# A change to a kernel

A Trainium2 kernel in raw Bass. Each change is traced through the code before it is run; then its result is given, and at the end why.

## The inputs

From the reference program:

~~~python
D_MODEL = 1024
BATCH = 1
SEQ = 512
DEPTH = 1
CHUNK = 64
EPS = 1e-6
POOL_WINDOWS = (2, 4, 8, 16)
POOL_WIDTH = D_MODEL
POOL_GROUP = POOL_WIDTH // len(POOL_WINDOWS)
LRU_WIDTH = D_MODEL
LRU_BLOCKS = 16
LRU_BLOCK = LRU_WIDTH // LRU_BLOCKS
CONV_WIDTH = 4
LRU_C = 8.0
SB_HEADS = 8
SB_HEAD_DIM = 128
SB_WIDTH = SB_HEADS * SB_HEAD_DIM
Q_BLOCK = 128
N_BRANCH = 3
IN_COLS = POOL_WIDTH + LRU_WIDTH + 3 * SB_WIDTH + N_BRANCH * D_MODEL
D_FF = ((8 * D_MODEL + 3 * 256 - 1) // (3 * 256)) * 256
DEPTH_2 = 2
HEAD_DIM = 64
MOBA_HEADS = 8
MOBA_BLOCK = 256
MOBA_TOPK = 3
MOBA_QCHUNK = 16
DIFF_HEADS = 4
DIFF_HEAD_DIM = 64
DIL_HEADS = 8
DIL_CONFIGS = ((128, 1), (512, 4), (2048, 16))
DIL_BLOCK = 128
MLA_HEADS = 4
MLA_Q_RANK = 256
MLA_KV_RANK = 128
MLA_NOPE_DIM = 128
MLA_ROPE_DIM = 64
MLA_V_DIM = 128
ROPE_THETA = 10000.0
REL_BUCKETS = 32
REL_MAX_DIST = 1024
N_BIAS_HEADS = MOBA_HEADS + DIFF_HEADS + DIL_HEADS
D_FF_2 = 2816
CONV_WIDTH_2 = 3
NEG = -1e30
def setup_inputs(seed=0):
    out = dict(first_inputs(seed))
    for name, value in second_inputs(seed + 1).items():
        if name != "x":
            out[name + "_2"] = value
    return out
def setup_inputs(seed=0):
    import zlib
    import numpy as np
    out = dict(_drawn_inputs(seed))
    spreads = {}
    factors = {'norm_mix': 3.035,
     'b_gate': 8.0,
     'b_rg': 8.0,
     'b_ig': 8.0,
     'q_norm': 8.0,
     'k_norm': 8.0,
     'norm_ffn': 3.776,
     'even_norm1_2': 4.173,
     'diff_subln_2': 5.131,
     'odd_norm1_2': 8.0,
     'mla_q_norm_2': 8.0,
     'mla_kv_norm_2': 8.0,
     'ffn_norm_2': 3.43,
     'ffn_conv_b_2': 4.972}
    for name, (base, spread) in spreads.items():
        noise = np.random.default_rng([zlib.crc32(name.encode()), seed]).standard_normal(out[name].shape)
        drawn = base * np.exp(spread * noise) if base else spread * noise
        out[name] = __import__('jax').numpy.asarray(drawn.astype(out[name].dtype))
    for name, factor in factors.items():
        out[name] = (out[name] * factor).astype(out[name].dtype)
    return out
~~~

## The kernel

This version passes the check below. Parts that the changes do not touch are left out, as marked.

~~~python
from contextlib import ExitStack
import math
import numpy as np
import concourse.bass as bass
from concourse import mybir
F32 = mybir.dt.float32
F32R = mybir.dt.float32r
ALU = mybir.AluOpType
ACT = mybir.ActivationFunctionType
AX = mybir.AxisListType
P = 128
S = 512
D = 1024
KT = D // P
NB = S // P
FF = 2816
FT = FF // P
HALF = FT // 2
EPS = 1e-6
CHUNK = KT * 2 * P
# ... lines 21 to 48 left out
UNITS = [(kind, n, u) for kind, pairs in (("diff", 4), ("moba", 4), ("dil", 4), ("mla", 2)) for n in range(pairs)
         for u in range(2)]
MOBA, DIL, MLA = 8, 16, 24
HEADS = MOBA // 2
FIRST = 4
STACKED = range(FIRST, len(UNITS))
def score_at(g, b):
# ... lines 56 to 64 stand in the diff
    SPARE[_use] = len(SPARE)
SPARE_BANK = {use: (7, 2)[n % 2] for use, n in SPARE.items()}
SCORES = ((0, 0), (1, 0), (0, P), (3, 0))
# ... lines 68 to 77 left out
TURN_BANK = (3, 0, 1, 6)
# ... lines 79 to 89 left out
def program(nc, wmain, wdown, xin, cols_in, mats_in, rg_in, rope_in, onehot_in, add_in, rel_in, lam_in, out, table):
# ... lines 91 to 103 left out
    xh = place("x_high", [P, KT, S], F32R)
    xl = place("x_low", [P, KT, S], F32R)
    cols = place("columns", [P, NCOL])
    mats = place("matrices", [P, 8, P])
    ones, ident, negtri, negones, negmask, mask01, small_rot, pick = (mats[:, j, :] for j in range(8))
# ... lines 109 to 112 left out
    gs = place("gate_scaled", [P, 2, S])
# ... lines 114 to 119 left out
        return place(name, shape, dt, at=arena + int(tile * T))
# ... lines 121 to 123 left out
    vt = over("v_tokens", [P, NB, D], 16)
# ... lines 125 to 135 left out
    both = over("both_parts", [P, 16], 42.25, F32R)
# ... lines 137 to 147 left out
    yt = over("y_tokens", [P, NB, D], 24)
    tq = over("probs", [P, NB, S], 32)
    pts = over("probs_t", [P, 2, S], 36)
# ... lines 151 to 163 left out
    YT = {("eout", 0): 4, ("eout", 1): 0, ("oout", 0): 0, ("oout", 1): 4}
# ... lines 165 to 174 left out
    rs = small[:, 8:16].rearrange("p (u q) -> p u q", u=2)
    rd = small[:, 16:24].rearrange("p (u q) -> p u q", u=2)
# ... lines 177 to 188 left out
    with ExitStack() as ctx:
        names = {}
        def sem(name):
            if name not in names:
                names[name] = ctx.enter_context(nc.semaphore(name))
            return names[name]
        bank = [ctx.enter_context(nc.psum_tensor(f"bank{b}", [P, S], F32)) for b in range(8)]
# ... lines 196 to 210 left out
        def repeat(eng, rounds, steps=None, per=0):
# ... lines 212 to 214 left out
            first = steps.n if steps else 0
# ... lines 216 to 230 left out
        def spare_bank(use):
            return bank[SPARE_BANK[use]][:, :]
        def spare_read(use):
            return sem(f"spare_read_{SPARE[use] % 2}")
        def spare_free(eng, *uses):
            for use in uses:
                eng.wait_ge(spare_read(use), SPARE[use] // 2 + 1)
        def score_bank(g, b):
            if g < MOBA:
                return bank[HEAD_SCORES[score_at(g, b) % 3]][:, 0:(b + 1) * P]
            return bank[SCORES[b][0]][:, SCORES[b][1]:SCORES[b][1] + (b + 1) * P]
        def probs(g, b):
            n = (b + 1) * P
# ... lines 244 to 249 stand in the diff
            return qs[:, g % 2, :]
        def stacks(g):
            u = g % 2
            if MOBA - 2 <= g < MOBA:
                return ytr[:, u, 0:S], ytr[:, 2 + u, 0:S], qkr[:, 3 + 4 * u, :]
            swapped = (tmpa_r if g >= DIL else gs_r)[:, 1, :] if u == 0 else tmpa_r[:, 0, :]
            return qs_r[:, u, :], gs_r[:, 0, :] if g >= MLA else tmpb_r[:, u, :], swapped
# ... lines 257 to 274 left out
        def _(sp_):
# ... lines 276 to 289 left out
            first, second = slice(0, CHUNK // 2), slice(CHUNK // 2, CHUNK)
# ... lines 291 to 314 left out
        def _(pe):
# ... lines 316 to 327 left out
            def acts(h, l, first=0, kts=KT):
                return [(h[:, first + k, :], l[:, first + k, :]) for k in range(kts)]
# ... lines 330 to 344 left out
            def both_columns(c, x, read, target, ready, x_ready, at, n):
                for j in range(2):
                    pe.wait_ge(sem(read), at + j + 1)
                for k in range(KT):
# ... lines 349 to 351 left out
                    for j in range(2):
                        last = products(bank[target + j][:, :], weights(c, j)[k:k + 1], x[k:k + 1],
                                        start=k == 0, stop=k == KT - 1)
                        if k == KT - 1:
                            last.then_inc(sem(ready), 1)
            def feature_major(name, chunks, x, ready, read, free_after, x_ready, norm=None, first=0):
# ... lines 358 to 361 left out
                def tiles(i, n, c, j):
                    pe.wait_ge(sem(read), i * 4 + (2 * n + j + 1))
                    products(bank[first + 2 * c + j][:, :], weights(c, j), x,
                             arrive=None if j else (i * 2, n0 + n, 2)).then_inc(sem(ready), 1)
# ... lines 366 to 374 left out
            def token_major(name, chunks, x, ready, read, free_after, behind_first=None):
# ... lines 376 to 379 left out
                for i in repeat(pe, chunks // 2):
                    for c in range(2):
                        w = [(wh[:, c, k * S:(k + 1) * S], wl[:, c, k * S:(k + 1) * S]) for k in range(KT // 2)]
                        for b in range(NB):
# ... lines 384 to 388 left out
                                            start=c == 0, stop=c == 1, arrive=None if b else (i * 2, n0 + c, 1))
                            if c == 1 or b == NB - 1:
# ... lines 391 to 397 stand in the diff
                if free:
                    pe.wait_ge(sem(free[0]), free[1])
                credit(read0, 2)
                credit(read1, 2)
                n0 = BASE[name]
                def part(i, n, c, x, read, x_ready=None):
                    if x_ready:
                        both_columns(c, x, read, 2 * c, ready, x_ready, at, n0 + 2 * n + c)
                        return
                    for j in range(2):
                        pe.wait_ge(sem(read), i * 2 + (at + 2 * n + j + 1))
                        products(bank[2 * c + j][:, :], weights(c, j), x,
                                 arrive=None if j else (i * 2, n0 + 2 * n + c, 2)).then_inc(sem(ready), 1)
                part(0, 0, 0, x0, read0, x0_ready)
                if norm:
                    norm_sum(norm)
                    pe.wait_ge(sem(free[0]), free[1] + 2)
                part(0, 0, 1, x1, read1, x1_ready)
                for i in repeat(pe, chunks // 2 - 1):
                    part(i, 1, 0, x0, read0)
                    part(i, 1, 1, x1, read1)
            def down(name, x, ready, read, free_after, x_ready, n):
# ... lines 420 to 423 left out
                def column(i, j):
                    pe.wait_ge(sem(read), i * 2 + (n * (KT + 2) + j + 1))
                    for c in range(2):
                        pe.wait_ge(sem(x_ready), n * FT + (c + 1) * HALF)
                        products(bank[j][:, :], weights(c, 0, HALF, P), x[c * HALF:(c + 1) * HALF],
                                 start=c == 0, stop=c == 1, arrive=(i * 4, n0 + 2 * j + c, 3))\
                            .then_inc(sem(ready), 1)
# ... lines 431 to 436 left out
            def last_column(chunk0, x, ready, read):
# ... lines 438 to 450 left out
                def spread(h):
# ... lines 452 to 467 left out
            def scores(g, b):
# ... lines 469 to 471 left out
                if b == 0:
                    if g < FIRST:
                        pe.wait_ge(sem("q_staged"), g + 1)
                    else:
                        pe.wait_ge(sem("k_low"), min(g, MLA) - FIRST + 1)
# ... lines 477 to 485 left out
                target = score_bank(g, b)
# ... lines 487 to 497 left out
            def transposes(g, b):
# ... lines 499 to 501 left out
                else:
                    pe.wait_ge(sem("p_ready"), 4 * g + b + 1)
                if 2 * v + b // 2:
                    pe.wait_ge(sem("pt_odd" if b % 2 else "pt_even"), 2 * v + b // 2)
                for k in range(b + 1):
                    last = pe.transpose(bank[4 + b % 2][:, k * P:(k + 1) * P], tq[:, b, k * P:(k + 1) * P], ident)
# ... lines 508 to 519 stand in the diff
                last.then_inc(sem("pv_done"), 1)
            def head_fill(n):
                moba_product(n // 4, 2 * (n % 4))
                moba_product(n // 4, 2 * (n % 4) + 1)
            def head_turn(h):
                target = spare(("eturn", h))
                pe.wait_ge(sem("y_token"), 4 * h + 4)
                turn(target, 4 + h).then_inc(sem("spare_ready"), 1)
# ... lines 528 to 552 left out
            def attend(first, end, values_read=None):
# ... lines 554 to 560 left out
                for g in range(first, end):
                    for b in range(NB):
# ... lines 563 to 565 left out
                        if not values_read or (g, b) != (first, 0):
                            fill(g, b)
                        if b:
                            values(g, b - 1)
                    values(g, NB - 1)
            def spare(use):
# ... lines 572 to 577 stand in the diff
                return last
            def moba_product(t, k):
                target = spare(("mq", t)) if k == 0 else spare_bank(("mq", t))
                if t % 2 == 0 and k % 2 == 0:
                    piece(0, BASE["mq"] + t // 2, k // 2)
                last = products(target, weights(t // 2 % 2, t % 2)[k:k + 1], acts(xh, xl)[k:k + 1], start=k == 0,
                                stop=k == KT - 1)
                if k == KT - 1:
                    last.then_inc(sem("spare_ready"), 1)
# ... lines 587 to 595 left out
            def first_half(name, t, k):
# ... lines 597 to 599 left out
                if k == 3:
                    last.then_inc(sem("spare_ready"), 1)
            def rotate(n):
                pe.wait_ge(sem("roped"), (2, 5, 7)[n])
                pe.matmul(spare(("rot", n)), small_rot, sines[:, n - 1, :] if n else pts[:, 1, :], start=True, stop=True)\
                  .then_inc(sem("spare_ready"), 1)
            def mla_query(j, k):
# ... lines 607 to 611 left out
                if k:
                    last.then_inc(sem("spare_ready"), 1)
            def mla_key(j):
                if j == 0:
                    chunk(0, BASE["mla"] + 1)
                products(spare(("uk", j)), weights(1, j, 1), [(ch[2], cl[2])]).then_inc(sem("spare_ready"), 1)
            def mla_value(b):
                tokens = slice(b * P, (b + 1) * P)
# ... lines 620 to 628 stand in the diff
                elif g == 9 and b < 3:
                    if b != 1:
# ... lines 631 to 636 stand in the diff
                    at = 4 * (g - DIL) + b
                    kind, n, ks = SLOTS[at]
                    if kind == "rot":
                        rotate(n)
                    elif kind == "uq":
# ... lines 642 to 647 left out
                    elif kind == "uv":
                        mla_value(n)
                elif (g, b) == (MLA, 0):
                    token_turn(3)
                else:
# ... lines 653 to 660 stand in the diff
                        for t in (6, 7):
# ... lines 662 to 675 stand in the diff
                pe.wait_ge(sem("qk_square"), 4 * (g + 1))
                for j in range(4):
                    last = pe.matmul(bank[4][32 * j:32 * (j + 1), :], pick[:, 15 - g:47 - g], sq[:, (4 * g + j) % 8, :],
                                     start=g == 0, stop=g == 3, tile_position=(0, 32 * j))
                last.then_inc(sem("qk_sum"), 1)
            mixed = acts(xh, xl)
# ... lines 682 to 807 left out
            def lru_gates(t):
# ... lines 809 to 817 left out
                first = 2 + 4 * (t % 2)
# ... lines 819 to 856 left out
            def pool_product(n, c):
                for g in range(2):
# ... lines 859 to 861 left out
                    for j in range(2):
# ... lines 863 to 866 left out
                        products(bank[2 * g + j][:, :], weights(n % 2, j, 2, at=g * 2 * 2 * P),
                                 acts(yh, yl, f, 2)).then_inc(sem("tile"), 1)
            for n, (kind, m) in enumerate(MIX):
# ... lines 870 to 874 left out
                for t in (2 * m, 2 * m + 1):
# ... lines 876 to 882 left out
                    else:
# ... lines 884 to 886 left out
                            pe.wait_ge(sem("lru_sigmoid"), 2 * KT)
                        if u == KT:
                            pe.wait_ge(sem("hl_ready"), KT)
# ... lines 890 to 896 stand in the diff
                     "f_low", n)
            ffn(0, 1)
            feature_major("eqk", 4, acts(xh, xl), "eqk_ready", "eqk_read", [], ("xl_ready", KT * 2), norm=2,
                          first=2)
            pe.wait_ge(sem("d_read"), 10)
            token_scales(2)
# ... lines 903 to 909 stand in the diff
            pe.wait_ge(sem("d_read"), 20)
            token_scales(4)
# ... lines 912 to 915 left out
                              stop=t != 0).then_inc(sem("c_sum"), 1)
            token_major("ov", 2, acts(xh, xl), "ov_ready", "ov_read", [("oqk_read", 16), ("token_copied", 3)],
# ... lines 918 to 924 stand in the diff
            def low(i, n, c, width=S, pieces=range(PIECES)):
                pool.wait_ge(high_ready, i + (n + 1))
# ... lines 927 to 942 left out
            def query(g):
                kind, n, u = UNITS[g]
                half = slice(64 * u, 64 * u + 64)
                if g >= MOBA:
                    pool.wait_ge(sem("s_ready"), 4 * (g - 1) if g > MOBA + 1 else 24)
# ... lines 948 to 954 left out
                if g >= MOBA:
                    pool.wait_ge(sem("s_read"), 4 * (g - 1) if g > MOBA else 24)
# ... lines 957 to 964 left out
            def key_low(g):
                natural, other = halves(g)
                target, source = stacks(g)[1], stack_sources(g)[1]
# ... lines 968 to 1064 left out
        def _(act):
            step = Steps(act, sem("act_step"))
# ... lines 1067 to 1101 left out
            def ffn(n, v, gain, g0):
# ... lines 1103 to 1107 left out
                        act.wait_ge(sem("f_scaled"), i * 2 + (n * (FT + 2) + j + 3))
# ... lines 1109 to 1122 left out
                        act.wait_ge(sem("f_prod"), i * 2 + (n * (FT + 2) + j + 3))
# ... lines 1124 to 1141 left out
            def exponent(g, b):
                u, n = UNITS[g][2], (b + 1) * P
                act.wait_ge(sem("s_read"), score_at(g, b) + 1)
                act.activation(probs(g, b), probs(g, b), ACT.Exp, bias=nm[:, u, b:b + 1], scale=-1.0,
                               accum_out=rs[:, u, b:b + 1]).then_inc(sem("p_ready"), 1)
            def stack_high(g, part):
                natural, _ = halves(g)
                n = UNITS[g][1]
                if part == 0:
                    if g < MOBA:
                        act.wait_ge(sem("s_ready"), 8 * (g // 2 - 1))
                    elif g < DIL:
                        spare_free(act, ("mq", 2 * n), ("mq", 2 * n + 1))
                        act.wait_ge(sem("s_ready"), max(4 * (g - 1), 24) if g > MOBA + 1 else 24)
# ... lines 1156 to 1159 left out
                elif g > MLA:
                    return
                target, source = stacks(g)[part], stack_sources(g)[part]
                act.activation(target[natural, :], source[natural, :], ACT.Copy).then_inc(sem("stack_high"), 1)
            def copy_even(g, b):
# ... lines 1165 to 1173 stand in the diff
                    if use:
                        act.wait_ge(sem("spare_ready"), SPARE[use] + 1)
                    act.wait_ge(raw_landed[c], 16 * (n // 2 + 1))
                half = act.activation(wh[:, c, part], raw[:, c, part], ACT.Copy)
                if second:
                    half.then_inc(high_ready, 1)
            def head_turn(h):
                act.wait_ge(sem("spare_ready"), SPARE["eturn", h] + 1)
# ... lines 1182 to 1213 left out
                    act.wait_ge(sem("ov_ready"), 5)
# ... lines 1215 to 1229 left out
            def diff_scales(h):
                d = dss[:, 4 * h:4 * h + 4]
                act.wait_ge(sem("y_read"), h + 1)
# ... lines 1233 to 1239 left out
            def diff_normed(h):
                act.wait_ge(sem("diff_scale"), 2 * h + 2)
                for q in range(NB):
                    y = yt[:, q, (4 + h) * P:(5 + h) * P]
                    act.activation(y, y, ACT.Copy, scale=dss[:, 4 * h + q:4 * h + q + 1]).then_inc(sem("y_token"), 1)
            def refilled(g, second):
# ... lines 1246 to 1255 left out
                elif g == 27:
                    spare_refill(("oout", 3), 0, BASE["oout"] + 2, second)
            def turn_high(name, half, t, source):
                act.activation(YS[name, half][0][t], source, ACT.Copy,
                               scale=col("subln" if name == "eout" else "one_scale", YT[name, half] + t))\
                   .then_inc(sem("turn_high"), 1)
# ... lines 1262 to 1273 stand in the diff
                    at = 4 * (g - DIL) + b
                    kind, n, ks = SLOTS[at]
                    if kind == "uq" and n < 4 and 1 in ks:
                        mla_copy(("uq", n), mla_qk[:, n, :], scale=192 ** -0.5)
                    elif kind == "oturn":
                        token_turn(n)
                    elif kind == "uk":
# ... lines 1281 to 1290 stand in the diff
                        act.wait_ge(sem(ready), 4)
                        refill(0, BASE[name] + 4)
                    split_x(v, t, gain, g0, (read, 4))
                act.wait_ge(sem(ready), KT)
                refill(1, BASE[name] + 5)
            def begin(c):
                act.wait_ge(begin_landed[c], 16)
                act.activation(wh[:, c, 0:CHUNK // 2], raw[:, c, 0:CHUNK // 2], ACT.Copy).then_inc(sem("begin_high"), 1)
# ... lines 1299 to 1326 left out
            act.activation(exact[:, :, :], mats[:, 1:5, :], ACT.Copy).then_inc(sem("exact_ready"), 1)
# ... lines 1328 to 1409 left out
            def lru_sigmoids(t):
# ... lines 1411 to 1413 left out
                first = 2 + 4 * (t % 2)
# ... lines 1415 to 1438 left out
            for t in range(KT + 1):
# ... lines 1440 to 1450 left out
                if t:
                    act.wait_ge(sem("p_ready_value"), t)
                    act.activation(yh[:, t - 1, :], tmpb[:, (t - 1) % 2, :], ACT.Copy).then_inc(sem("p_high"), 1)
            act.preload_act_table(ACT.Sigmoid)
            for n, (kind, m) in enumerate(MIX):
# ... lines 1456 to 1474 left out
                for t in (2 * m, 2 * m + 1):
                    if kind == "g0y":
                        act.wait_ge(sem("lru_h"), KT)
                        act.activation(hh[:, t, :], hs[:, t, :], ACT.Copy).then_inc(sem("hh_ready"), 1)
                    if kind == "g1y":
                        act.wait_ge(sem("merged"), 2 * KT + t + 1)
                        act.activation(yh[:, t, :], merged[:, t, :], ACT.Copy).then_inc(sem("yh1_ready"), 1)
            projected_out("out", "out_ready", "out_read", 1, "norm_ffn", 0)
            ffn(0, 1, "even_norm", 0)
            deviation(2)
            refills("eqk", 4, "eqk_ready", 2)
            act.preload_act_table_set("natural_log_exp_and_others")
# ... lines 1487 to 1493 stand in the diff
            act.wait_ge(sem("oqk_read"), 16)
            for t in range(3):
                if t == 2:
                    for g in (DIL, DIL + 1):
# ... lines 1498 to 1505 left out
            for t in range(3):
                act.wait_ge(sem("c_normed"), t + 1)
# ... lines 1508 to 1514 stand in the diff
        def _(dve):
            step = Steps(dve, sem("dve_step"))
            def inverse(v):
                dve.wait_ge(sem("std_ready"), v + 1)
                dve.reciprocal(rstd[:, :], tmpb[:, 1, :]).then_inc(sem("rstd_ready"), 1)
                dve.wait_ge(sem("rstd_ready"), v + 1)
            def norm_last():
# ... lines 1522 to 1529 left out
                def invert(h):
                    pair = slice(2 * h, 2 * h + 2)
                    dve.wait_ge(sem("std_ready"), 7 + h)
                    dve.reciprocal(last_rstd[:, pair], last_std[:, pair]).then_inc(sem("rstd_ready"), 1)
# ... lines 1534 to 1548 left out
            def scaled_copies(name, chunks, ready, read, scale, first=0):
                for i in repeat(dve, chunks // 2):
                    for c in range(2):
                        for j in range(2):
                            dve.wait_ge(sem(ready), i * 4 + (2 * c + j + 1))
# ... lines 1554 to 1599 left out
            def ffn(n, v, gain, g0):
                inverse(v)
                for i in repeat(dve, FT // 2, step, 2 if n else 0):
                    for j in range(2):
                        dve.wait_ge(sem("f_ready"), i * 4 + (n * 2 * FT + j + 1))
                        dve.tensor_tensor(gs[:, j, :] if n else tmpa[:, j, :], bank[j][:, :], rstd[:, :], ALU.mult)\
                           .then_inc(sem("f_scaled"), 1)
                    if n:
                        for j in range(2):
                            k = 3 * (n - 1) * FT
                            dve.wait_ge(sem("f_conv0"), i * 2 + ((n - 1) * FT + j + 1))
# ... lines 1611 to 1616 left out
                    for j in range(2):
                        dve.wait_ge(sem("f_ready"), i * 4 + (n * 2 * FT + j + 3))
                        dve.wait_ge(sem("f_gate"), i * 2 + (n * FT + j + 1))
                        dve.tensor_tensor(tmpb[:, j, :], tmpa[:, j, :], bank[2 + j][:, :], ALU.mult)\
                           .then_inc(sem("f_prod"), 1)
                    for j in range(2):
                        dve.wait_ge(sem("f_high"), i * 2 + (n * FT + j + 1))
                        dve.tensor_tensor(tile(al, i * 2 + j), tmpb[:, j, :], tile(ah, i * 2 + j).bitcast(F32),
                                          ALU.subtract).then_inc(sem("f_low"), 1)
                    dve.wait_ge(sem("f_low"), i * 2 + (n * FT + 2))
                residual("d_ready", "d_read", v + 1, gain, g0, n)
            def shifted(g, b):
# ... lines 1629 to 1631 left out
                dve.wait_ge(sem("s_ready"), score_at(g, b) + 1)
                if turn_at(g):
                    dve.wait_ge(sem("t_ready"), 4 * (turn_at(g) - 1) + b + 1)
# ... lines 1635 to 1638 left out
            def stack_low(g, part):
                natural, other = halves(g)
                target, source = stacks(g)[part], stack_sources(g)[part]
                dve.wait_ge(sem("stack_high"), stacked_high(g, part))
                dve.tensor_tensor(target[other, :], source[natural, :], target[natural, :].bitcast(F32), ALU.subtract)\
                   .then_inc(sem("k_low" if part else "q_low"), 1)
            def copy_odd(g, b):
# ... lines 1646 to 1653 stand in the diff
                dve.wait_ge(sem("p_ready"), score_at(2 * h + 1, b) + 1)
                rd2, ratio = head_rd[:, h % 2, :, b:b + 1], head_ratio[:, b:b + 1]
                step(dve.reciprocal(rd2, rs[:, :, b:b + 1]))
                step(dve.tensor_scalar(ratio, rs[:, 0, b:b + 1], nlam, rd2[:, 1, :], ALU.mult, ALU.mult))
                dve.scalar_tensor_tensor(probs(2 * h, b), probs(2 * h + 1, b), ratio, probs(2 * h, b), ALU.mult,
                                         ALU.add).then_inc(sem("p_merged"), 1)
            def head_normalised(h):
                dve.wait_ge(sem("pv_done"), 4 * h + 4)
                y = yt[:, :, (4 + h) * P:(5 + h) * P]
                dve.tensor_tensor(y, blocks(bank[6][:, :]), head_rd[:, h % 2, 0, :].unsqueeze(2).to_broadcast([P, NB, P]),
# ... lines 1664 to 1675 stand in the diff
                turn_low("oout", 0, n, spare_bank(("oturn", n)), 8 + n + 1, spare_read(("oturn", n)))
            def attend_heads():
                for b in range(NB):
# ... lines 1679 to 1718 left out
            def moba_copy(t):
                target = t // 2 + 4 * (t % 2)
                dve.wait_ge(sem("spare_ready"), SPARE["mq", t] + 1)
                dve.scalar_tensor_tensor(qk[:, target, :], spare_bank(("mq", t)), col("even_scale", target), rstd[:, :],
                                         ALU.mult, ALU.mult).then_inc(spare_read(("mq", t)), 1)
            def turn_low(name, half, t, source, high, read):
                dve.wait_ge(sem("turn_high"), high)
                h, l = YS[name, half]
                dve.scalar_tensor_tensor(l[t], source, col("subln" if name == "eout" else "one_scale", YT[name, half] + t),
                                         h[t].bitcast(F32), ALU.mult, ALU.subtract).then_inc(read, 1)
            def half_added(name, t):
                dve.wait_ge(sem("spare_ready"), SPARE[name, t] + 1)
                dve.tensor_tensor(xT[:, t, :], xT[:, t, :], spare_bank((name, t)), ALU.add)\
                   .then_inc(spare_read((name, t)), 1)
            def key_parts():
                x = qk[:, 11, :]
                dve.wait_ge(sem("rope_landed"), 16)
                dve.tensor_tensor(pts[:, 1, :], x, rope[:, 1, :], ALU.mult).then_inc(sem("roped"), 1)
                dve.tensor_tensor(x, x, rope[:, 0, :], ALU.mult).then_inc(sem("roped"), 1)
            def query_parts(n):
                use = ("uq", 3 + n)
                dve.wait_ge(sem("spare_ready"), SPARE[use] + 1)
# ... lines 1741 to 1745 left out
                dve.sem_inc(spare_read(use), 1)
            def rotated(n):
                x, use = qk[:, 11 + n, :], ("rot", n)
                dve.wait_ge(sem("spare_ready"), SPARE[use] + 1)
                dve.tensor_tensor(x, x, spare_bank(use), ALU.add).then_inc(spare_read(use), 1)
                spare_free(dve, use)
                dve.sem_inc(sem("roped"), 1)
            def spare_out(g, b):
                if (g, b) == (MOBA, 3):
                    moba_copy(7)
                elif g == 9 and b % 2:
                    head_turn(2 + b // 2)
# ... lines 1758 to 1772 stand in the diff
                    at = 4 * (g - MLA) + b - 1
# ... lines 1774 to 1781 stand in the diff
            for t in range(KT):
                dve.wait_ge(sem("xh_ready"), t + 1)
                dve.scalar_tensor_tensor(xl[:, t, :], xT[:, t, :], col("norm_mix", t), xh[:, t, :].bitcast(F32),
# ... lines 1785 to 2008 left out
            for t in range(3):
                c = qk[:, 8 + t, :]
                gain = col("mla_q_norm", t) if t < 2 else col("mla_kv_norm", 0)
# ... lines 2012 to 2068 left out
def _layout(x, norm_mix, w_in, b_gate, w_pool, pool_scale, conv_w, conv_b, w_rg, b_rg, w_ig, b_ig, lru_lambda,
# ... lines 2070 to 2076 left out
    ffn = lambda l: _pairs(ffn_w_in_2[l][:, FF:], ffn_w_in_2[l][:, :FF])
# ... lines 2078 to 2136 left out
~~~

## The check

Each version is built for the chip and then run in the instruction-level simulator with its race detector on. The run must end, and the outputs must be finite and agree with the reference within bounds. A version can fail by a data race, a semaphore race, a deadlock, NaN or inf, wrong values, a read of memory that it has not written, or a refusal by the build. The simulator fills memory that was never written with NaN and refuses most reads of bytes that still belong to an earlier tile. The race detector takes semaphore waits and drains, with what follows from them, as order. Queue order serves between TensorE's matmuls and transposes, except in the row-tile case below; on another engine it does not order a compute instruction's write after an earlier compute instruction's read, whatever the distance. It also counts as data races, when nothing orders them, two engines on one PSUM bank and 32-partition quadrant, reads included; two matmuls from different row tiles of one tiling mode into one bank and quadrant; and two Pool instructions in which different Q7 cores both read or both write the same 16 partitions, the cores being counted from each operand's start partition. A wait on an engine's compute instruction covers its earlier compute instructions. Most reads of SBUF or PSUM bytes last written under another tensor's name are refused, padding included.

## Change 1, to the kernel above

~~~diff
--- before.py
+++ after.py
@@ -56,9 +56,14 @@
     return 8 * (g // 2) + 2 * b + g % 2 if g < MOBA else 4 * g + b
 def turn_at(g):
     return g // 2 if g < MOBA else g - HEADS
+def result_at(g):
+    return g // 2 if g < MLA else MLA // 2 + g - MLA
+def paired(g):
+    return MOBA <= g < MLA
 SPARE = {}
 for _use in ([("mq", t) for t in range(4)] + [("eturn", 0), ("mq", 4), ("mq", 5), ("eturn", 1), ("mq", 6), ("mq", 7)]
-             + [("eturn", 2), ("eturn", 3)] + [("eout", t) for t in range(6)]
+             + [("eturn", 2), ("eturn", 3), ("eout", 0), ("eturn", 4), ("eout", 1), ("eout", 2), ("eturn", 5), ("eout", 3)]
+             + [("eout", 4), ("eturn", 6), ("eout", 5), ("eturn", 7)]
              + [("rot", 0), ("uq", 4), ("uq", 5), ("rot", 1), ("oturn", 0), ("uq", 0), ("rot", 2), ("uq", 1), ("uq", 2)]
              + [("oturn", 1), ("uq", 3)] + [("uk", j) for j in range(4)] + [("uv", 0), ("uv", 1), ("oturn", 2)]
              + [("uv", 2), ("uv", 3), ("oturn", 3)] + [("oout", t) for t in range(6)]):
@@ -244,6 +249,12 @@
             if g < MOBA and g % 2:
                 return (rope[:, 1, 3 * P:4 * P], gs[:, 0, 0:n], rope[:, 1, 0:n], rope[:, 0, :])[b]
             return tq[:, b, 0:n]
+        def turned(g, b):
+            if paired(g) and g % 2 == 0:
+                return yt[:, b, 0:(b + 1) * P]
+            return pts[:, b % 2, 0:(b + 1) * P]
+        def copy_after(g, b):
+            return 4 * result_at(g) + b - (3 if paired(g) and g % 2 == 0 else 1)
         def staged(g):
             if g < MOBA and g // 2 % 2:
                 return yt[:, g % 2, 0:S]
@@ -391,7 +402,7 @@
                                 last.then_inc(sem(ready), 1)
                             if behind_first and c == 0 and b == 0:
                                 behind_first()
-            def paired(name, chunks, x0, x1, ready, read0, read1, free_after, x0_ready=None, x1_ready=None,
+            def two_inputs(name, chunks, x0, x1, ready, read0, read1, free_after, x0_ready=None, x1_ready=None,
                        norm=None, at=0, free=None):
                 for s, v in free_after:
                     pe.wait_ge(sem(s), v)
@@ -508,12 +519,22 @@
                 last.then_inc(sem("t_ready"), 1)
             def values(g, b):
                 kind, m, u = UNITS[g]
+                if paired(g) and u == 0:
+                    return
                 v = turn_at(g)
                 pe.wait_ge(sem("pt_odd" if b % 2 else "pt_even"), 2 * v + b // 2 + 1)
-                if b == 0 and v:
-                    pe.wait_ge(sem("y_read"), v)
-                dh, c = {"moba": (64, m * P + 64 * u), "dil": (64, m * P + 64 * u), "diff": (P, m * P + 4 * P),
-                         "mla": (P, (4 + 2 * m + u) * P)}[kind]
+                if b == 0 and result_at(g):
+                    pe.wait_ge(sem("y_read"), result_at(g))
+                if paired(g):
+                    for k in range(b + 1):
+                        for j, turned in enumerate((yt, pts)):
+                            at = 64 * j
+                            last = pe.matmul(bank[6][at:at + 64, b * P:(b + 1) * P], vt[:, k, m * P + at:m * P + at + 64],
+                                             turned[:, b % (2 if j else NB), k * P:(k + 1) * P], start=k == 0, stop=k == b,
+                                             tile_position=(0, at))
+                    last.then_inc(sem("pv_done"), 1)
+                    return
+                dh, c = {"diff": (P, m * P + 4 * P), "mla": (P, (4 + 2 * m + u) * P)}[kind]
                 for k in range(b + 1):
                     last = pe.matmul(bank[6][:, b * dh:(b + 1) * dh], pts[:, b % 2, k * P:(k + 1) * P],
                                      vt[:, k, c:c + dh], start=k == 0, stop=k == b)
@@ -572,6 +593,11 @@
                 if SPARE[use] > 1:
                     pe.wait_ge(spare_read(use), SPARE[use] // 2)
                 return spare_bank(use)
+            def factors(target, n):
+                pe.wait_ge(sem("rd_ready"), n + 1)
+                for b in range(NB):
+                    last = pe.transpose(target[:, b * P:(b + 1) * P], gs[:, n // HEADS, b * P:(b + 1) * P], ident)
+                return last
             def turn(target, t):
                 for b in range(NB):
                     last = pe.transpose(target[:, b * P:(b + 1) * P], yt[:, b, t * P:(t + 1) * P], ident)
@@ -620,9 +646,7 @@
                 products(spare(("uv", b)), [(ch[2][:, tokens], cl[2][:, tokens])],
                          [(wh[:, 1, 4 * P:8 * P], wl[:, 1, 4 * P:8 * P])]).then_inc(sem("spare_ready"), 1)
             def token_turn(n):
-                target = spare(("oturn", n))
-                pe.wait_ge(sem("y_read"), turn_at(DIL + 2 * n + 2))
-                turn(target, n).then_inc(sem("spare_ready"), 1)
+                factors(spare(("oturn", n)), HEADS + n).then_inc(sem("spare_ready"), 1)
             def fill(g, b):
                 if g == MOBA:
                     moba_product(7, 4 + b)
@@ -631,6 +655,8 @@
                         head_turn(2 + b // 2)
                 elif g < DIL:
                     at = 4 * (g - 9) + b - 3
+                    if g % 2 == 0 and b == 3:
+                        factors(spare(("eturn", g // 2 - 1)), g // 2 - 5).then_inc(sem("spare_ready"), 1)
                     if at < 24:
                         first_half("eout", at // 4, at % 4)
                 elif g < MLA:
@@ -653,8 +679,8 @@
                     at = 4 * (g - MLA) + b - 1
                     for n in range(24 * at // 15, 24 * (at + 1) // 15):
                         first_half("oout", n // 4, n % 4)
-            def project_out(name, ready, read, units, turned):
-                first, heads = YT[name, 1], 2 if name == "eout" else 1
+            def project_out(name, ready, read, units):
+                first = YT[name, 1]
                 pe.wait_ge(sem("s_read"), 4 * units)
                 for h in range(4):
                     if h == 3:
@@ -662,14 +688,19 @@
                             pe.wait_ge(sem("pt_odd" if t % 2 else "pt_even"), 2 * turn_at(units))
                             for k in range(4):
                                 out_product(name, 0, t, k, bank[OUT_BANK[t]][:, :])
-                    pe.wait_ge(sem("y_read"), turn_at(units) - heads * (3 - h))
-                    turn(bank[TURN_BANK[h]], first + h).then_inc(sem("turned"), 1)
+                    if name == "oout":
+                        pe.wait_ge(sem("y_read"), result_at(units) - (3 - h))
+                        turn(bank[TURN_BANK[h]], first + h).then_inc(sem("turned"), 1)
+                    elif h == 3:
+                        factors(spare(("eturn", 7)), 3).then_inc(sem("spare_ready"), 1)
                 credit(read, 4)
                 spare_free(pe, (name, 4), (name, 5))
                 for t in range(KT):
                     for k in range(4):
-                        if t == 0:
-                            pe.wait_ge(sem("turn_read"), turned + k + 1)
+                        if t == 0 and name == "eout":
+                            spare_free(pe, ("eturn", HEADS + k))
+                        elif t == 0:
+                            pe.wait_ge(sem("turn_read"), k + 1)
                         last = out_product(name, 1, t, k, bank[OUT_BANK[t]][:, :])
                     last.then_inc(sem(ready), 1)
             def qk_sums(g):
@@ -890,7 +921,7 @@
                         column(kind, t, 6 + t % 2, states if u >= KT else branch, "wpool_low" if u == 0 else None)
             feature_major("out", 4, branch, "out_ready", "out_read", [], ("yl1_ready", 0))
             def ffn(n, v):
-                paired(f"ffn{n}", FT, acts(xh, xl), acts(xh, xl), "f_ready", "f_scaled", "f_prod", [],
+                two_inputs(f"ffn{n}", FT, acts(xh, xl), acts(xh, xl), "f_ready", "f_scaled", "f_prod", [],
                        x0_ready=("xl_ready", KT * v), norm=v, at=n * (FT + 2),
                        free=(("out_read", "eo_read", "oo_read")[n], 10))
                 down(f"down{n}", acts(ah, al, 0, FT), "d_ready", "d_read", [("f_scaled", (n + 1) * (FT + 2))],
@@ -903,7 +934,7 @@
             token_major("ev", 4, acts(xh, xl), "ev_ready", "ev_read", [("eqk_read", 12), ("token_copied", 2)])
             attend_heads()
             attend(MOBA, DIL)
-            project_out("eout", "eo_ready", "eo_read", DIL, 0)
+            project_out("eout", "eo_ready", "eo_read", DIL)
             ffn(1, 3)
             feature_major("oqk", 6, acts(xh, xl), "oqk_ready", "oqk_read", [], ("xl_ready", KT * 4), norm=4,
                           first=2)
@@ -918,7 +949,7 @@
                         compressed_sums)
             pe.wait_ge(sem("c_var"), 2)
             attend(DIL, len(UNITS), ("ov_read", 4))
-            project_out("oout", "oo_ready", "oo_read", len(UNITS), 4)
+            project_out("oout", "oo_ready", "oo_read", len(UNITS))
             ffn(2, 5)
         @block.gpsimd
         def _(pool):
@@ -1165,9 +1196,8 @@
                 n = 4 * turn_at(g) + b
                 act.wait_ge(sem("t_ready"), n + 1)
                 if n >= 2:
-                    act.wait_ge(sem("pv_done"), n - 1)
-                act.activation(pts[:, 0, 0:(b + 1) * P], bank[4][:, 0:(b + 1) * P], ACT.Copy)\
-                   .then_inc(sem("pt_even"), 1)
+                    act.wait_ge(sem("pv_done"), copy_after(g, b))
+                act.activation(turned(g, b), bank[4][:, 0:(b + 1) * P], ACT.Copy).then_inc(sem("pt_even"), 1)
             def spare_refill(use, c, n, second):
                 part = slice(CHUNK // 2, CHUNK) if second else slice(0, CHUNK // 2)
                 if not second:
@@ -1262,12 +1292,17 @@
             def mla_copy(use, target, **kw):
                 act.wait_ge(sem("spare_ready"), SPARE[use] + 1)
                 act.activation(target, spare_bank(use), ACT.Copy, **kw).then_inc(spare_read(use), 1)
+            def pair_turn(n):
+                act.wait_ge(sem("y_read"), HEADS + n + 1)
+                turn_high("eout", 1, n, spare_bank(("eturn", HEADS + n)))
             def token_turn(n):
-                act.wait_ge(sem("spare_ready"), SPARE["oturn", n] + 1)
+                act.wait_ge(sem("y_read"), result_at(DIL) + n + 1)
                 turn_high("oout", 0, n, spare_bank(("oturn", n)))
             def spare_out(g, b):
                 if g == 9 and b in (0, 2):
                     head_turn(2 + b // 2)
+                elif MOBA < g < DIL and g % 2 == 0 and b == 3:
+                    pair_turn(g // 2 - 5)
                 elif (g, b) == (MLA, 0):
                     token_turn(3)
                 elif DIL <= g < MLA:
@@ -1281,10 +1316,13 @@
                         mla_copy(("uk", n), mla_qk[:, 4 + n, :])
                     elif kind == "uv":
                         mla_copy(("uv", n), vt[:, n, S:2 * S])
-            def project_out(name, ready, read, v, gain, g0, turned):
-                for h in range(4):
-                    act.wait_ge(sem("turned"), turned + h + 1)
-                    turn_high(name, 1, h, bank[TURN_BANK[h]][:, :])
+            def project_out(name, ready, read, v, gain, g0):
+                if name == "eout":
+                    pair_turn(3)
+                else:
+                    for h in range(4):
+                        act.wait_ge(sem("turned"), h + 1)
+                        turn_high(name, 1, h, bank[TURN_BANK[h]][:, :])
                 refill(1, BASE[name] + 3)
                 for t in range(KT):
                     if t == 3:
@@ -1487,7 +1525,7 @@
             value_refills("ev", 4, "ev_ready")
             attend_heads()
             attend(MOBA, DIL)
-            project_out("eout", "eo_ready", "eo_read", 3, "ffn_norm", 0, 0)
+            project_out("eout", "eo_ready", "eo_read", 3, "ffn_norm", 0)
             ffn(1, 3, "odd_norm", 0)
             deviation(4)
             refills("oqk", 6, "oqk_ready", 2)
@@ -1508,7 +1546,7 @@
                 act.activation(ch[t], qk[:, 8 + t, :], ACT.Copy).then_inc(sem("ch_ready"), 1)
             value_refills("ov", 2, "ov_ready")
             attend(DIL, len(UNITS))
-            project_out("oout", "oo_ready", "oo_read", 5, "ffn_norm", 8, 4)
+            project_out("oout", "oo_ready", "oo_read", 5, "ffn_norm", 8)
             ffn(2, 5, None, 0)
             last_deviations()
         @block.vector
@@ -1646,8 +1684,8 @@
                 n = 4 * turn_at(g) + b
                 dve.wait_ge(sem("t_ready"), n + 1)
                 if n >= 2:
-                    dve.wait_ge(sem("pv_done"), n - 1)
-                dve.tensor_copy(pts[:, 1, 0:(b + 1) * P], bank[5][:, 0:(b + 1) * P]).then_inc(sem("pt_odd"), 1)
+                    dve.wait_ge(sem("pv_done"), copy_after(g, b))
+                dve.tensor_copy(turned(g, b), bank[5][:, 0:(b + 1) * P]).then_inc(sem("pt_odd"), 1)
             def blocks(t, n=P):
                 return t.rearrange("p (b n) -> p b n", b=NB)
             def merge(h, b):
@@ -1664,12 +1702,31 @@
                                   ALU.mult).then_inc(sem("y_read"), 1)
             def normalised(g):
                 kind, n, u = UNITS[g]
-                dve.wait_ge(sem("pv_done"), 4 * turn_at(g) + 4)
+                if paired(g):
+                    dve.wait_ge(sem("p_ready"), score_at(g, 3) + 1)
+                    step(dve.reciprocal(rd[:, u, :], rs[:, u, :]))
+                    if u:
+                        if MOBA + 1 < g < DIL:
+                            dve.wait_ge(sem("spare_ready"), SPARE["eturn", g // 2 - 1] + 1)
+                        elif g > DIL + 1:
+                            dve.wait_ge(sem("spare_ready"), SPARE["oturn", (g - DIL) // 2 - 1] + 1)
+                        dve.tensor_copy(gs[:, int(g > DIL), :].rearrange("p (b u f) -> p b u f", b=NB, u=2),
+                                        rd.rearrange("p u b -> p b u").unsqueeze(3).to_broadcast([P, NB, 2, 64]))\
+                           .then_inc(sem("rd_ready"), 1)
+                    return
+                dve.wait_ge(sem("pv_done"), 4 * result_at(g) + 4)
                 step(dve.reciprocal(rd[:, u, :], rs[:, u, :]))
-                dh, c = (P, (4 + 2 * n + u) * P) if kind == "mla" else (64, n * P + 64 * u)
-                dve.tensor_tensor(yt[:, :, c:c + dh], blocks(bank[6][:, 0:NB * dh]),
-                                  rd[:, u, :].unsqueeze(2).to_broadcast([P, NB, dh]), ALU.mult)\
+                c = (4 + 2 * n + u) * P
+                dve.tensor_tensor(yt[:, :, c:c + P], blocks(bank[6][:, :]),
+                                  rd[:, u, :].unsqueeze(2).to_broadcast([P, NB, P]), ALU.mult)\
                    .then_inc(sem("y_read"), 1)
+            def pair_normalised(r, target):
+                spread = gs[:, r // HEADS - 1, :]
+                step(dve.tensor_copy(spread, target))
+                dve.wait_ge(sem("pv_done"), 4 * r + 4)
+                dve.tensor_tensor(target, bank[6][:, :], spread, ALU.mult).then_inc(sem("y_read"), 1)
+            def pair_turn(n):
+                turn_low("eout", 1, n, spare_bank(("eturn", HEADS + n)), HEADS + n + 1, spare_read(("eturn", HEADS + n)))
             def head_turn(h):
                 turn_low("eout", 0, h, spare_bank(("eturn", h)), h + 1, spare_read(("eturn", h)))
             def token_turn(n):
@@ -1758,15 +1815,26 @@
                 elif 10 <= g < DIL:
                     if b == 2:
                         half_added("eout", g - 10)
+                    if g % 2 == 0 and b == 3:
+                        dve.wait_ge(sem("spare_ready"), SPARE["eturn", g // 2 - 1] + 1)
+                        pair_normalised(g // 2 - 1, spare_bank(("eturn", g // 2 - 1)))
+                    if g % 2 and b == 0 and g > 10:
+                        pair_turn(g // 2 - 5)
                 elif DIL <= g < MLA:
                     at = 4 * (g - DIL) + b
                     kind, n, ks = SLOTS[at]
                     if at and SLOTS[at - 1][0] == "oturn":
                         token_turn(SLOTS[at - 1][1])
+                    if kind == "oturn":
+                        dve.wait_ge(sem("spare_ready"), SPARE["oturn", n] + 1)
+                        pair_normalised(result_at(DIL) + n, spare_bank(("oturn", n)))
                     if kind == "rot":
                         rotated(n)
                     elif kind == "uq" and n >= 4 and 1 in ks:
                         query_parts(n - 3)
+                elif (g, b) == (MLA, 0):
+                    dve.wait_ge(sem("spare_ready"), SPARE["oturn", 3] + 1)
+                    pair_normalised(result_at(DIL) + 3, spare_bank(("oturn", 3)))
                 elif (g, b) == (MLA, 1):
                     token_turn(3)
                 elif g > MLA or g == MLA and b > 1:
@@ -1774,8 +1842,13 @@
                     if 24 * at // 15 // 4 < 24 * (at + 1) // 15 // 4:
                         half_added("oout", 24 * at // 15 // 4)
             def project_out(name, ready, read, v, gain, g0, high):
-                for h in range(4):
-                    turn_low(name, 1, h, bank[TURN_BANK[h]][:, :], high + h + 1, sem("turn_read"))
+                if name == "eout":
+                    dve.wait_ge(sem("spare_ready"), SPARE["eturn", 7] + 1)
+                    pair_normalised(result_at(DIL) - 1, spare_bank(("eturn", 7)))
+                    pair_turn(3)
+                else:
+                    for h in range(4):
+                        turn_low(name, 1, h, bank[TURN_BANK[h]][:, :], high + h + 1, sem("turn_read"))
                 spare_free(dve, (name, 4), (name, 5))
                 residual(ready, read, v, gain, g0, banks=OUT_BANK)
             dve.wait_ge(cols_landed, 16)
~~~

### Trace

1. Hunks in order.
- Tables: adds `result_at`, `paired`; `SPARE` gains eturn 4..7.
- Helpers: `turned` (yt for even paired g, else pts), `copy_after`.
- PE: old `paired` becomes `two_inputs`. `values` skips u=0 and does two heads into bank 6, partitions 0:64 and 64:128. `factors` transposes gs into a spare bank. `token_turn`, `fill` and `project_out` use it.
- ACT: the even copy takes its new target and wait; `pair_turn`, `token_turn` and `project_out` change.
- DVE: the odd copy, `normalised`, `pair_normalised`, `pair_turn`, spare work and `project_out` change. New semaphore: `rd_ready`.

2. Spare numbering. mq/eturn up to eturn3 occupy 0..11. Then eout0=12, eturn4=13, eout1=14, eout2=15, eturn5=16, eout3=17, eout4=18, eturn6=19, eout5=20, eturn7=21. rot0 moves from 18 to 22, so the later uses keep their bank parity.

3. Does PE issue in that order? `at = 4 * (g - 9) + b - 3` gives eout0 at (9,3)..(10,2). At (10,3) `factors` precedes eout1, k=0. eout2 starts at (11,3). At (12,3) eturn5 precedes eout3. eout4 starts at (13,3). At (14,3) eturn6 precedes eout5. eturn7 is in `project_out`. This matches.

4. Can `pe.wait_ge(spare_read(use), SPARE[use] // 2)` block for ever? eout2 at (11,3) needs eturn4 read, which is DVE `pair_turn(0)` at (11,0). eturn5 at (12,3) needs eout1, added at (11,2). eout4 at (13,3) needs eturn5, read at (13,0). eturn6 at (14,3) needs eout3, added at (13,2). eout5 needs eout4, added at (14,2). eturn7 needs eturn6, read at (15,0). All releases lie earlier in the program, and each parity increments in index order.

5. Result counts. Heads give 4 results, pairs 8, MLA 4. Pair r=4 (g=8,9) raises `pv_done` to 20, and `dve.wait_ge(sem("pv_done"), 4 * r + 4)` asks 20. g=24 has result 12 and waits for 52. The first values of result r wait `y_read` r. Final `oout` waits are 16-(3-h), that is 13..16. These agree.

6. Copy reuse. Odd g=11, b=0 waits 4*5-1=19, which is values of result 4, b=2, the last reader of pts[0]. b=2 waits 21, after b=0 of result 5. Even g=10, b=0 waits 20-3=17, after result 4, b=0 read yt block 0. b=3 waits 20. g=24, b=0 waits 47, values of result 11, b=2. Each value names the exact reader.

7. Are both copied inputs visible to PE? `values(9,b)` waits `2 * v + b // 2 + 1` with v=turn_at(9)=5. The counters include g=8's copies, and yt block b and pts slot b%2 come from the same engine. Both are covered. yt columns 0:512 held `ytr` operands for g=6,7; copying for g=8 needs its `t_ready`, which covers earlier PE reads. Head results are in columns 512 and up.

8. Matmul layout. The stationary operand is vt [128 keys, 64 dims], the moving one [128 keys, 128 queries], the output [64, 128]. `tile_position=(0, at)` agrees with output partition 0 or 64. Both are in row tile 0 and write different quadrants. The Trainium skill's PSUM page makes the cleared zero region bank × written quadrants, so the two interleaved groups do not clear each other; the b groups within a half run one after another. The local loop name `turned` shadows the helper only inside `values`, which never calls it.

9. Factors layout. gs is written as (b,u,f)=4×2×64 from rd broadcast. Transposing block b puts u*64+f on partitions and queries on columns, the same as bank 6. `pair_normalised` copies the spare bank into gs through `step`, then multiplies bank 6 by SBUF gs. That is one PSUM tensor input and an fp32 PSUM output, both legal.

10. gs hazards. Moba uses gs[:,0], and its swapped operand is gs_r[:,1]. Dil uses gs[:,1], and its swapped operand is tmpa. MLA uses gs_r[:,0]. For g=11, `normalised` waits eturn4; for g=19 it waits oturn0. Its preceding stepped reciprocal covers the earlier DVE multiply that read gs. rd reuse at 10 is preceded by the (10,3) spare wait if `normalised` follows it; the call positions are left out.

11. ACT handoff. `pair_turn(0)` waits `y_read` 5, after the multiply has written the spare bank. DVE `turn_low` waits `turn_high` 5, then increments `spare_read`. Dil n waits `y_read` 9+n and `turn_high` 9+n. No two engines hold the bank at once.

12. Could (MLA,0) deadlock? PE `factors` waits `rd_ready` 8 from `normalised(23)`, while DVE waits for oturn3. This closes if DVE calls `normalised(23)` before `spare_out(24,0)`. The call site and `SLOTS` are left out. The old PE `token_turn(3)` at this place already required `y_read` for g=23, so it could not depend on a later PE fill.

13. eout projection. eout4 and eout5 now both sit in bank 7, and eturn7 in bank 2. `spare_free(pe, (name, 4), (name, 5))` therefore no longer clears bank 2. For t=0 the k=0 wait covers only eturn4; eturn7 is awaited at k=3. Is `OUT_BANK[0]` 2? If so, PE writes bank 2 while DVE or ACT uses eturn7; if it is another bank, t≥1 comes after the eturn7 wait. `OUT_BANK` is left out, so this stays open. Bank 6 is released before t=1 by the chain through `pair_turn(3)`.

14. `YS["eout",1]` is now written from (10,3) rather than after attention. Its placement is left out, so an overlap with live attention data cannot be shown.

15. `turn_read` and `turned` now serve oout alone and start at 0; the waits h+1 and k+1 match.

16. Weighing: every printed count, layout and slot reuse closes. The riskiest new access is the eturn7 bank beside the t=0 output product, partly closed by `spare_free(pe, ("eturn", HEADS + k))`. A data race there or in the YS placement would be the first fault; the forecast is a pass.

Verdict before the run: it passes the check (chance of passing: 66 in 100).

### Result

The version passed the check. It also gave the right result on a Trainium2 chip.

## Why change 1 passed

A near version failed with a data race:

~~~text
PsumBankConflict: PSUM bank conflict (core 0): DVE READ(bank2) and the earlier PE WRITE(bank2) both use PSUM bank 2, partitions 0-31, and nothing orders them: the earlier instruction is PE instruction #7387 and engine DVE is only synchronized with PE instructions through #7370.
Prior Instruction I-6503 :  PE Matmult wait:S[spare_read_1]>=10 out=[dt.float32@bank2_set:[[512, 128], [1, 512]]] in=[dt.float32@probs_t_93_set+512:[[1024, 128], [1, 512]], dt.float32@matrices_56_set+768:[[1024, 128], [1, 128]]] start_tensor_calc=True stop_tensor_calc=True tile_size=(128, 128) tile_position=(0, 0)  update:S[spare_ready]++1
[cut]
~~~

From that version to this one (the hunks that bear on the fault; 7 others are left out):

~~~diff
--- before.py
+++ after.py
@@ -64,5 +64,5 @@
 for _use in ([("mq", t) for t in range(4)] + [("eturn", 0), ("mq", 4), ("mq", 5), ("eturn", 1), ("mq", 6), ("mq", 7)]
              + [("eturn", 2), ("eturn", 3), ("eout", 0), ("eturn", 4), ("eout", 1), ("eout", 2), ("eturn", 5), ("eout", 3)]
-             + [("eout", 4), ("eturn", 6), ("eout", 5)]
+             + [("eout", 4), ("eturn", 6), ("eout", 5), ("eturn", 7)]
              + [("rot", 0), ("uq", 4), ("uq", 5), ("rot", 1), ("oturn", 0), ("uq", 0), ("rot", 2), ("uq", 1), ("uq", 2)]
              + [("oturn", 1), ("uq", 3)] + [("uk", j) for j in range(4)] + [("uv", 0), ("uv", 1), ("oturn", 2)]
@@ -693,13 +693,13 @@
                         turn(bank[TURN_BANK[h]], first + h).then_inc(sem("turned"), 1)
                     elif h == 3:
-                        factors(bank[TURN_BANK[0]], 3).then_inc(sem("turned"), 1)
+                        factors(spare(("eturn", 7)), 3).then_inc(sem("spare_ready"), 1)
                 credit(read, 4)
                 spare_free(pe, (name, 4), (name, 5))
                 for t in range(KT):
                     for k in range(4):
-                        if t == 0 and name == "eout" and k < 3:
-                            spare_free(pe, ("eturn", 4 + k))
+                        if t == 0 and name == "eout":
+                            spare_free(pe, ("eturn", HEADS + k))
                         elif t == 0:
-                            pe.wait_ge(sem("turn_read"), turned + (k + 1 if name == "oout" else 1))
+                            pe.wait_ge(sem("turn_read"), k + 1)
                         last = out_product(name, 1, t, k, bank[OUT_BANK[t]][:, :])
                     last.then_inc(sem(ready), 1)
~~~

The fragile place is the numbering of `SPARE`, since `SPARE_BANK` takes `(7, 2)[n % 2]` from it. Here `("eturn", 7)` is entry 21, so `("rot", 0)` is 22 and lies in bank 7. In the kernel before the change it was 18, also bank 7, and every later use moves by the same even 4.

The near version left `("eturn", 7)` out of the table and used `bank[TURN_BANK[0]]` instead. Then `("rot", 0)` was 21, bank 2. The message fits exactly: the PE write goes to `bank2`, waits `spare_read_1` >= 10 (21 // 2), and reads matrices at +768, which is `small_rot`, and `probs_t` at +512, which is `pts[:, 1, :]`. That is `rotate(0)`.

The DVE read is not named. Likely it drains an earlier bank 2 result of the odd layer's projections. The tenth `spare_read_1` increment is the read of eturn6 at (15,0), before such a reader, so the wait does not cover it.

The deciding rule, two engines on one bank and quadrant with nothing ordering them, is in the message, and the Trainium skill's PSUM page states the same. That the even shift protects bank 2 follows from the code and the two runs; the other wait on bank 2's earlier reader is not printed.

The trace in hindsight. The forecast was right. Step 2 decided it: `("rot", 0)` goes from 18 to 22, so the later uses keep their banks. It did not say what an odd shift would break, and step 16 ranked the eturn7 bank as riskiest instead. Steps 12, 13 and 14 met left-out lines: the DVE call order with `SLOTS`, `OUT_BANK`, and the placement of `YS`. The pass shows no deadlock at (MLA, 0) and no detected conflict around eturn7 or the early `YS` writes; the chip run adds a right result. It does not show the value of `OUT_BANK[0]`.

To carry over. When entries are added to a table whose index parity picks a PSUM bank, recount the first use after the insertion: an odd shift moves it to the other bank, whose earlier non-spare reader its counter may not cover.
